# A change to a kernel

A Trainium2 kernel in Tile. Each change is traced through the code before it is run; then its result is given, and at the end why.

## The inputs

From the reference program:

~~~python
D_MODEL = 1024
BATCH = 1
SEQ = 512
DEPTH = 2
HEAD_DIM = 64
N_MIXERS = 4
HEADS_PER_MIXER = D_MODEL // (N_MIXERS * HEAD_DIM)
MIX_WIDTH = N_MIXERS * HEADS_PER_MIXER * HEAD_DIM
A_HEADS = HEADS_PER_MIXER
DILATED_BRANCHES = ((128, 1), (512, 4), (2048, 16))
B_Q_HEADS = HEADS_PER_MIXER
B_KV_HEADS = HEADS_PER_MIXER // 2
B_GROUP = B_Q_HEADS // B_KV_HEADS
B_RADIUS = 128
C_HEADS = HEADS_PER_MIXER
C_QK_DIM = HEAD_DIM // 2
C_V_DIM = HEAD_DIM
D_HEADS = HEADS_PER_MIXER
D_Q_RANK = 3 * D_MODEL // 8
D_KV_RANK = D_MODEL // 8
D_NOPE_DIM = HEAD_DIM
D_ROPE_DIM = HEAD_DIM // 2
D_V_DIM = HEAD_DIM
ROPE_THETA = 10000.0
N_ALIBI_HEADS = A_HEADS + B_Q_HEADS + C_HEADS
QUERY_BLOCK = 128
D_FF = ((8 * D_MODEL + 767) // 768) * 256
A_IN = 3 * A_HEADS * HEAD_DIM
B_IN = (B_Q_HEADS + 2 * B_KV_HEADS) * HEAD_DIM
C_IN = C_HEADS * (4 * C_QK_DIM + C_V_DIM)
D_IN = D_Q_RANK + D_KV_RANK + D_ROPE_DIM
IN_WIDTH = A_IN + B_IN + C_IN + D_IN
RMS_EPS = 1e-6
NEG_INF = -1e30
def setup_inputs(seed: int = 0) -> dict:
    key = jax.random.key(seed)
    ks = jax.random.split(key, 23)
    L, D = DEPTH, D_MODEL
    f32 = jnp.float32
    def dense(k, shape, fan_in, gain=1.0):
        return gain * fan_in ** -0.5 * jax.random.normal(k, shape, f32)
    def norm_gain(k, n):
        return 1.0 + 0.05 * jax.random.normal(k, (L, n), f32)
    return {
        'x': jax.random.normal(ks[0], (BATCH, SEQ, D), f32),
        'c': jax.random.normal(ks[1], (BATCH, D), f32),
        'positions': (jax.random.randint(ks[2], (BATCH, 1), 0, SEQ, dtype=jnp.int32)
                      + jnp.arange(SEQ, dtype=jnp.int32)[None, :]),
        'w_ada': dense(ks[3], (L, D, 6 * D), D, 0.5),
        'b_ada': 0.01 * jax.random.normal(ks[4], (L, 6 * D), f32),
        'g_pre_mix': norm_gain(ks[5], D),
        'g_post_mix': norm_gain(ks[6], D),
        'w_in': dense(ks[7], (L, D, IN_WIDTH), D),
        'sink_logits': 0.5 * jax.random.normal(ks[8], (L, B_Q_HEADS), f32),
        'lam_q1': LAMBDA_STD * jax.random.normal(ks[9], (L, C_QK_DIM), f32),
        'lam_k1': LAMBDA_STD * jax.random.normal(ks[10], (L, C_QK_DIM), f32),
        'lam_q2': LAMBDA_STD * jax.random.normal(ks[11], (L, C_QK_DIM), f32),
        'lam_k2': LAMBDA_STD * jax.random.normal(ks[12], (L, C_QK_DIM), f32),
        'g_diff': norm_gain(ks[13], C_V_DIM),
        'g_mla_q': norm_gain(ks[14], D_Q_RANK),
        'g_mla_kv': norm_gain(ks[15], D_KV_RANK),
        'w_uq': dense(ks[16], (L, D_Q_RANK, D_HEADS * (D_NOPE_DIM + D_ROPE_DIM)), D_Q_RANK),
        'w_ukv': dense(ks[17], (L, D_KV_RANK, D_HEADS * (D_NOPE_DIM + D_V_DIM)), D_KV_RANK),
        'w_out': dense(ks[18], (L, MIX_WIDTH, D), MIX_WIDTH),
        'g_pre_ffn': norm_gain(ks[19], D),
        'g_post_ffn': norm_gain(ks[20], D),
        'w_gate_up': dense(ks[21], (L, D, 2 * D_FF), D),
        'w_down': dense(ks[22], (L, D_FF, D), D_FF),
    }
def setup_inputs(seed=0):
    import zlib
    import numpy as np
    out = dict(_drawn_inputs(seed))
    spreads = {}
    factors = {'sink_logits': 28.072,
     'lam_q1': 8.0,
     'lam_k1': 8.0,
     'lam_q2': 2.669,
     'lam_k2': 3.662,
     'g_diff': 15.4,
     'g_mla_q': 8.0,
     'g_mla_kv': 8.0,
     'g_post_ffn': 2.863}
    for name, (base, spread) in spreads.items():
        noise = np.random.default_rng([zlib.crc32(name.encode()), seed]).standard_normal(out[name].shape)
        drawn = base * np.exp(spread * noise) if base else spread * noise
        out[name] = jnp.asarray(drawn.astype(out[name].dtype))
    for name, factor in factors.items():
        out[name] = (out[name] * factor).astype(out[name].dtype)
    return out
~~~

## The kernel

This version passes the check below. Parts that the changes do not touch are left out, as marked.

~~~python
import math
from collections import deque
from contextlib import ExitStack
import numpy as np
import concourse.bass as bass
import concourse.tile as tile
from concourse import mybir
from concourse._compat import with_exitstack
from concourse.masks import make_identity
F32 = mybir.dt.float32
F32R = mybir.dt.float32r
BF16 = mybir.dt.bfloat16
I32 = mybir.dt.int32
A = mybir.AluOpType
AF = mybir.ActivationFunctionType
AX = mybir.AxisListType
L, D, T, FF = 2, 1024, 512, 2816
KC = D // 128
NT = T // 128
NF = FF // 128
EPS = 1e-6
NEG = -1e30
SLOPES = [2.0 ** (-8.0 * j / 12.0) for j in range(1, 13)]
SL_B, SL_C, SL_A = SLOPES[0:4], SLOPES[4:8], SLOPES[8:12]
D_SCALE = 96.0 ** -0.5
NB = 48
C_BADA, C_GPM, C_GQM, C_GPF, C_GQF = 0, 48, 56, 64, 72
C_GD, C_GQ, C_GKV, C_N = 80, 81, 84, 85
K_MA, K_MB, K_SM = 0, 4 * 896, 4 * 896 + 384
K_BLK, K_CQ, K_AQ, K_BQ, K_INV = 0, 2, 4, 6, 8
K_SMALL = 24
TILES_BIAS, TILES_PT = 3, 4
LENT = 4
EARLY = 6
SOFTMAX_FIRST = 40
ADA_TICKS = (4, 4, 4, 4, 2, 2, 4)
class Pool2:
    def __init__(self, tiles):
        self.full_free = deque(tiles)
        self.half_free = deque()
        self.home = {}
    def full(self):
        return self.full_free.popleft()
    def put(self, t):
        self.full_free.append(t)
    def half(self):
        if not self.half_free:
            t = self.full_free.popleft()
            a, b = t[:, 0:512], t[:, 512:1024]
            self.home[id(a)] = (a, b, t)
            self.home[id(b)] = (b, a, t)
            self.half_free.extend((a, b))
        return self.half_free.popleft()
    def put_half(self, a):
        _, other, t = self.home[id(a)]
        for i, o in enumerate(self.half_free):
            if o is other:
                del self.half_free[i]
                del self.home[id(a)], self.home[id(other)]
                self.full_free.append(t)
                return
        self.half_free.append(a)
class Ring:
    def __init__(self, items):
        self.q = deque(items)
    def get(self):
        return self.q.popleft()
    def put(self, *xs):
        self.q.extend(xs)
def f(ap):
    return ap.bitcast(F32)
@with_exitstack
def hybrid_encoder(ctx: ExitStack, tc: tile.TileContext, x_in, c_in, pos_in, cols_in, rows_in, ktab_in, wada, wz, wst,
                   wva, wd2, wout, wgu, wdn, out):
    nc = tc.nc
    sb = ctx.enter_context(tc.tile_pool(name="sb", bufs=1))
    psp = ctx.enter_context(tc.tile_pool(name="psp", bufs=1, space=bass.MemoryType.PSUM))
    dr = ctx.enter_context(tc.tile_pool(name="dr", bufs=1, space=bass.MemoryType.DRAM))
    act, dve, pool, pe, sync = nc.scalar, nc.vector, nc.gpsimd, nc.tensor, nc.sync
    tags = {}
    def persist(name, shape, dt=F32):
        t = sb.tile(shape, dt, name=name)
        tags[id(t)] = name
        return t
    def retype(t, dt=F32):
        n = sb.tile([128, 1024], dt, name=tags[id(t)], tag=tags[id(t)])
        tags[id(n)] = tags[id(t)]
        return n
    bank = [psp.tile([128, 512], F32, name=f"bank{i}") for i in range(8)]
    hT = persist("hT", [128, 2, KC, T], F32R)
    W = Ring([persist(f"w{i}", [128, 1024], F32R) for i in range(8)])
    R = Pool2([persist(f"r{i}", [128, 1024], F32R) for i in range(NF)])
    RAW = Ring([persist(f"raw{i}", [128, 1024]) for i in range(4)])
    FS = Pool2([persist(f"f{i}", [128, 1024]) for i in range(8)])
    cact = persist("cact", [128, D])
    ident = persist("ident", [128, 128])
    kcst = persist("kcst", [128, K_SMALL])
    cols = persist("cols", [128, L, C_N])
    mod = persist("mod", [128, L, NB])
    rcol = persist("rcol", [128, 24])
    nsink = persist("nsink", [128, L * 4])
    nlam = persist("nlam", [128, L])
    pcol = persist("pcol", [128, NT])
    dcol = persist("dcol", [128, 16])
    ncol = persist("ncol", [128, 16])
    epst = persist("epst", [128, 1])
    one = persist("one", [128, 1])
    sml = persist("sml", [128, 128])
    state = {"s": 0}
    def small(n=1):
        s = state["s"]
        if s + n > 128:
            s = 0
        state["s"] = s + n
        return sml[:, s:s + n]
    x_mid = [dr.tile([T, D], F32, name=f"xmid{i}") for i in range(2 * L)]
    rows_d = [dr.tile([24, 128], F32, name=f"rowsd{i}") for i in range(2 * L)]
    tab_d = dr.tile([128, 6, T], F32, name="tabd")
    bias_d = dr.tile([128, 16, T], F32, name="biasd")
    rms_d = [dr.tile([24, 128], F32, name=f"rmsd{i}") for i in range(L)]
    den_d = [dr.tile([8, 128], F32, name=f"dend{i}") for i in range(6 * L)]
    tok_d = dr.tile([128, 256], F32, name="tokd")
    def dram_ap(t, offset, ap):
        a = t[:] if not isinstance(t, bass.AP) else t
        return bass.AP(tensor=a.tensor, offset=a.offset + offset, ap=ap)
    make_identity(nc, ident)
    dve.memset(epst[:], EPS)
    dve.memset(one[:], 1.0)
    sync.dma_start(cact[:], dram_ap(c_in, 0, [[0, 128], [1, D]]))
    todo = deque()
    def tick(n):
        for _ in range(n):
            if todo:
                todo.popleft()()
    def load_unit(src, w=1024, on_pool=False, tiles=None):
        raw = RAW.get()
        hi, lo = tiles or (W.get(), W.get())
        sync.dma_start(raw[:, :w], src)
        act.activation(hi[:, :w], raw[:, :w], AF.Copy)
        if on_pool:
            pool.tensor_tensor(lo[:, :w // 2], raw[:, :w // 2], f(hi[:, :w // 2]), A.subtract)
            dve.tensor_tensor(lo[:, w // 2:w], raw[:, w // 2:w], f(hi[:, w // 2:w]), A.subtract)
        else:
            dve.tensor_tensor(lo[:, :w], raw[:, :w], f(hi[:, :w]), A.subtract)
        RAW.put(raw)
        return hi, lo
    def free_unit(u):
        W.put(*u)
    def mm3(ps, a, b, start, stop):
        pe.matmul(ps, a[0], b[0], start=start, stop=False)
        pe.matmul(ps, a[0], b[1], start=False, stop=False)
        pe.matmul(ps, a[1], b[0], start=False, stop=stop)
    def hk(kc, lo, hi):
        return hT[:, 0, kc, lo:hi], hT[:, 1, kc, lo:hi]
    def gemm_z(ps, unit, lo=0, hi=T):
        for kc in range(KC):
            s = slice(kc * 128, kc * 128 + 128)
            mm3(ps[:, lo:hi], (unit[0][:, s], unit[1][:, s]), hk(kc, lo, hi), kc == 0, kc == KC - 1)
    def split(hi, lo, src):
        act.activation(hi, src, AF.Copy)
        dve.tensor_tensor(lo, src, f(hi), A.subtract)
    def ada_chunk(l, e):
        raw = RAW.get()
        sync.dma_start(raw[:], wada[l, e])
        dve.scalar_tensor_tensor(raw[:], raw[:], 1.0, cact[:], A.mult, A.mult, accum_out=mod[:, l, e:e + 1])
        RAW.put(raw)
    def col(l, c, n=8):
        return cols[:, l, c:c + n]
    def modcol(l, part):
        return mod[:, l, part * 8:part * 8 + 8]
    def add_bias(l, part):
        dve.tensor_tensor(modcol(l, part), modcol(l, part), col(l, C_BADA + part * 8), A.add)
    def make_rows(idx, ps, gate, pre):
        l, part, g = gate
        add_bias(l, part)
        dve.tensor_tensor(rcol[:, 0:8], modcol(l, part), col(l, g), A.mult)
        if pre:
            l, psc, psh, g = pre
            add_bias(l, psc)
            add_bias(l, psh)
            dve.scalar_tensor_tensor(rcol[:, 8:16], modcol(l, psc), 1.0, col(l, g), A.add, A.mult)
            dve.tensor_copy(rcol[:, 16:24], modcol(l, psh))
        n = 24 if pre else 8
        cols_to_rows(rcol[:, 0:n], n, rows_d[idx], ps)
    def rsqrt_col(ss, n):
        r = small()
        act.activation(r, ss, AF.Sqrt, bias=epst[:], scale=1.0 / n)
        dve.reciprocal(r, r)
        return r
    def rsqrt_cols(v, n):
        y, t = small(n), small(n)
        dve.tensor_scalar(y.bitcast(I32), v.bitcast(I32), -0.5, float(0x5F3759DF), A.mult, A.add)
        dve.tensor_scalar(v, v, -0.5, None, A.mult)
        for _ in range(4):
            dve.tensor_tensor(t, y, y, A.mult)
            dve.tensor_tensor(t, t, v, A.mult)
            dve.scalar_tensor_tensor(y, t, 1.5, y, A.add, A.mult)
        return y
    def cols_to_rows(c, n, d, ps):
        tmp = RAW.get()
        pe.transpose(ps[0:n, 0:128], c, ident[:])
        act.activation(tmp[0:n, 0:128], ps[0:n, 0:128], AF.Copy)
        sync.dma_start(d[0:n, :], tmp[0:n, 0:128])
        RAW.put(tmp)
    def boundary_start(idx, src, pre):
        st = {"idx": idx, "src": src, "pre": pre}
        names = ("G", "S", "H") if pre else ("G",)
        for i, nme in enumerate(names):
            st[nme] = FS.full()
            sync.dma_start(st[nme][:], dram_ap(rows_d[idx], i * D, [[0, 128], [1, D]]))
        st["scr"] = FS.half()
        st["junk"] = st["scr"][:, 0:256].bitcast(BF16)
        st["own"] = [FS.full() for _ in range(min(4, len(FS.full_free)))]
        st["raw"] = [RAW.get(), RAW.get()]
        st["ring"] = Ring(st["own"] + st["raw"] + ([cact] if idx else []))
        return st
    def boundary_end(st):
        for nme in ("G", "S", "H") if st["pre"] else ("G",):
            FS.put(st[nme])
        for t in st["own"]:
            FS.put(t)
        RAW.put(*st["raw"])
        FS.put_half(st["scr"])
# ... lines 224 to 227 left out
        ss = small(4)
# ... lines 229 to 254 left out
        def transposed():
            for e in range(2):
                for k in range(4):
                    pe.transpose(y[e][:, k * 128:k * 128 + 128], yt[:, e * 512 + k * 128:e * 512 + k * 128 + 128], ident[:])
                src = y[e][:].rearrange("p (k t) -> p k t", k=4)
                split(hT[:, 0, e * 4:e * 4 + 4, rows], hT[:, 1, e * 4:e * 4 + 4, rows], src)
            st["ring"].put(yt)
        st[t] = transposed
    BS, BT, BO, BG = Ring(bank[0:2]), Ring(bank[2:4]), Ring(bank[6:8]), Ring(bank[4:6])
    env = {}
    def evac(ps, scale, lo=None):
        raw = RAW.get()
        hi = raw[:, 0:512].bitcast(F32R)
        lo = raw[:, 512:1024].bitcast(F32R) if lo is None else lo
        act.activation(hi, ps[:], AF.Copy, scale=scale)
        dve.scalar_tensor_tensor(lo, ps[:], scale, f(hi), A.mult, A.subtract)
        return raw, hi, lo
    def evac_q(ps, scale):
        q = q0, q1 = R.half(), R.half()
        raw, hi, lo = evac(ps, scale)
        for dst, src in ((q0[0:64], hi[0:64]), (q0[64:128], lo[0:64]), (q1[0:64], lo[64:128]), (q1[64:128], hi[64:128])):
            sync.dma_start(f(dst), f(src))
        RAW.put(raw)
        return q
    def evac_k(ps):
        k, kl = (R.half(), R.half()), R.half()
        raw, hi, _ = evac(ps, 1.0, kl)
        for g in range(2):
            for h in range(2):
                sync.dma_start(f(k[g][h * 64:h * 64 + 64]), f(hi[g * 64:g * 64 + 64]))
        RAW.put(raw)
        return k, kl
    def evac_k_shared(ps):
        k, kls = (R.half(), R.half()), (R.half(), R.half())
        raw, hi, lo = evac(ps, 1.0)
        for dst, src in ((k, hi), (kls, lo)):
            for g in range(2):
                for h in range(2):
                    sync.dma_start(f(dst[g][h * 64:h * 64 + 64]), f(src[g * 64:g * 64 + 64]))
        RAW.put(raw)
        return k, kls
    fst = {"steps": deque(), "tiles": 1, "k": 0, "n": 0, "done": 0}
    def fill_with(steps, tiles):
        fill_rest()
        fst.update(steps=deque(steps), tiles=tiles, k=0, n=len(steps), done=0)
    def fill_rest():
        while fst["steps"]:
            fst["steps"].popleft()()
    def fill_tile():
        fst["k"] += 1
        while fst["steps"] and fst["done"] < fst["n"] * fst["k"] / fst["tiles"]:
            fst["done"] += 1
            fst["steps"].popleft()()
    def z_steps(unit, use, cuts=4, done=None):
        st = {}
        def part(a, b):
            def run():
                if a == 0:
                    st["u"], st["ps"] = unit(), BG.get()
                u, ps = st["u"], st["ps"]
                for kc in range(a, b):
                    s = slice(kc * 128, kc * 128 + 128)
                    mm3(ps[:], (u[0][:, s], u[1][:, s]), hk(kc, 0, T), kc == 0, kc == KC - 1)
                if b == KC:
                    done(u)
                    BG.put(ps)
                    use(ps)
# ... lines 322 to 324 left out
    def stacks4(xy, q):
        res = []
        for g in range(4):
            s = R.half()
            for c in range(2):
                src = f(xy[g * 32:g * 32 + 32, :])
                ap = [src.ap[0], [1, 1024]] if q else [src.ap[0], [0, 2], [1, 512]]
                sync.dma_start(f(s[c * 64:c * 64 + 64]), bass.AP(tensor=src.tensor, offset=src.offset + (0 if q else c * 512), ap=ap))
            res.append(s)
        return res
    def split32(ps_ap, scale):
        xy = W.get()
        act.activation(xy[:, 0:512], ps_ap, AF.Copy, scale=scale)
        dve.scalar_tensor_tensor(xy[:, 512:1024], ps_ap, scale, f(xy[:, 0:512]), A.mult, A.subtract)
        return xy
    def scores64(ps, w, q, k, kl, odd, i, ks, last=True):
        qa = q[odd][:, i * 128:i * 128 + 128]
        hr = slice(odd * 64, odd * 64 + 64)
        pe.matmul(ps[:, :w], qa, k[odd][:, ks], start=True, stop=False)
        pe.matmul(ps[:, :w], qa[hr], kl[hr, ks], start=False, stop=last)
    def key_range(kind, i):
        if kind == "B":
            return max(0, i - 1), min(NT, i + 2)
        return 0, NT
    def softmax(kind, l, h, i, S, w, ks):
        with tc.high_priority(offset=SOFTMAX_FIRST):
            P = env["P"].get()
# ... lines 352 to 372 left out
    def softmax_diff(l, h, i, qs, ks_):
        with tc.high_priority(offset=SOFTMAX_FIRST):
            PP = env["PP"].get()
            nm, r = small(2), small()
            den = (dcol[:, h * 4 + i:h * 4 + i + 1], small())
            for m in range(2):
                S = BS.get()
# ... lines 380 to 388 left out
    def attn_head(kind, l, h, score, vap):
        O = BO.get()
        for half in range(2):
# ... lines 392 to 394 left out
            for i in (2 * half, 2 * half + 1):
                a, b = key_range(kind, i)
                w, ks = (b - a) * 128, slice(a * 128, b * 128)
                if kind == "C":
                    PP = softmax_diff(l, h, i, *score)
                    P = PP[:, 0:512]
                else:
                    S = BS.get()
                    score(S, w, h, i, ks)
                    P = softmax(kind, l, h, i, S, w, ks)
# ... lines 405 to 414 left out
                def dst(p):
                    return p[:].rearrange("p (k q) -> p k q", q=256)[:, a - k0:b - k0, qs]
# ... lines 417 to 428 left out
        return O
    def pair_out(O0, O1, m=None):
        m = FS.half() if m is None else m
        act.activation(m[0:64], O0[64:128], AF.Copy)
        dve.tensor_tensor(m[0:64], O0[0:64], m[0:64], A.add)
        act.activation(m[64:128], O1[0:64], AF.Copy)
        dve.tensor_tensor(m[64:128], O1[64:128], m[64:128], A.add)
        BO.put(O0, O1)
        return m
    def store_mix(chunk, m, free=True):
        r = R.full()
        split(r[:, 0:512], r[:, 512:1024], m)
        if free:
            FS.put_half(m)
        env["mix"][chunk] = r
    def norm_steps(d, p, chunk, m):
        st = {}
        def rows():
            ps = BT.get()
            r = ncol[:, p * 8:p * 8 + 8]
            dve.reciprocal(r, r)
            cols_to_rows(r, 8, d, ps)
            BT.put(ps)
            raw = RAW.get()
            for j in range(2):
                sync.dma_start(raw[j * 64:j * 64 + 64, 0:512], dram_ap(d, j * 512, [[0, 64], [1, 512]]))
            st["raw"] = raw
        def divide():
            raw = st["raw"]
            pool.tensor_tensor(m, m, raw[:, 0:512], A.mult)
            RAW.put(raw)
            store_mix(chunk, m)
        return [rows, divide]
    def half_of(kts):
        return lambda kt, h: kts[kt][:, h * 128:h * 128 + 128]
    def v_hilo(dst, src):
        d = dst.rearrange("p (h two c) -> p h two c", two=2, c=64)
        s = src.rearrange("p (h c) -> p h c", c=64)
        split(d[:, :, 0, :], d[:, :, 1, :], s)
# ... lines 468 to 483 left out
    def bias_a(i, pair):
        b = RAW.get()
        o = K_MA + 2 * pair * 896 + 384 - 128 * i
        sync.dma_start(b[:].rearrange("p (h s) -> p h s", h=2), ktab_in[:, o:o + 1792].rearrange("p (h s) -> p h s", h=2)[:, :, 0:512])
        for j in range(2):
            pool.tensor_tensor(b[:, j * 512:j * 512 + 512], b[:, j * 512:j * 512 + 512], env["nd"][i], A.add)
        sync.dma_start(bias_d[:, i * 4 + 2 * pair:i * 4 + 2 * pair + 2, :], b[:].rearrange("p (h s) -> p h s", h=2))
        RAW.put(b)
    def angles():
        tmp = retype(R.full())
        w = NT * 16
        N, AN, Q = (tmp[:, i * w:i * w + w] for i in range(3))
        P4 = AN.rearrange("p (t c) -> p t c", c=16)
        inv = kcst[:, K_INV:K_INV + 16]
        for t in range(NT):
            dve.tensor_scalar(P4[:, t, :], inv, pcol[:, t:t + 1], None, A.mult)
        dve.tensor_scalar(N, AN, 1.0 / (2.0 * math.pi), 12582912.0, A.mult, A.add)
        dve.tensor_scalar(N, N, 12582912.0, None, A.subtract)
        for c in (-6.28125, -1.93500518798828125e-3, -3.0199159819567e-7):
            dve.scalar_tensor_tensor(AN, N, c, AN, A.mult, A.add)
        dve.tensor_scalar(N, AN, math.pi / 2, None, A.add)
        dve.tensor_scalar(Q, N, math.pi, -2.0 * math.pi, A.is_gt, A.mult)
        dve.tensor_tensor(Q, Q, N, A.add)
        PI = 3.1415925
# ... lines 508 to 511 left out
        W4 = retype(W.get())
        full = W4[:].rearrange("p (s t g c) -> p s t g c", s=2, g=8, c=16)
        for g in range(8):
            pool.tensor_scalar(full[:, 0, :, g, :], Q.rearrange("p (t c) -> p t c", c=16), 1.0, 1.0, A.mult, A.mult)
            pool.tensor_scalar(full[:, 1, :, g, :], P4, 1.0 if g % 2 else -1.0, 1.0, A.mult, A.mult)
        R.put(retype(tmp, F32R))
        return W4
    def angles_out(W4):
        tok = W4[:].rearrange("p (s t c) -> p s t c", s=2, c=128)
        for j in range(2):
# ... lines 522 to 525 left out
            b = RAW.get()
            act.activation(b[:, 0:512], ps[:], AF.Copy)
            BG.put(ps)
            sync.dma_start(tab_d[:, 4 + j, :], b[:, 0:512])
            RAW.put(b)
        W.put(retype(W4, F32R))
    def mixer(l, tile2=None):
# ... lines 533 to 537 left out
        got = {}
        def load_next():
            k = queue.popleft()
            src = {"z": wz, "e": wd2, "v": wva}[k[0]][l, k[1]] if k[0] != "o" else wout[l, 0, k[1]]
            ready[k] = load_unit(src, 1024, True)
        def prefetch():
            while queue and len(W.q) >= 2 + env["reserve"]:
                load_next()
        def take(*k):
            while k not in ready:
                load_next()
            return ready.pop(k)
        def done(u):
            free_unit(u)
            prefetch()
        VC = [R.half() for _ in range(NT)]
        VBt = [R.half() for _ in range(2)]
        VB = [VBt[t // 2][:, (t % 2) * 256:(t % 2) * 256 + 256] for t in range(NT)]
        def st_cols(j):
            return slice(j * 128, j * 128 + 128)
        def z_part(ps, u, j, kc, a=0, b=T):
            mm3(ps[:, a:b], (u[0][:, st_cols(j)], u[1][:, st_cols(j)]), hk(kc, a, b), kc == 0, kc == KC - 1)
        def v_part(ps, u, t, kc):
            s = slice(512, 960)
            mm3(ps[:, 0:448], hk(kc, t * 128, t * 128 + 128), (u[0][:, s], u[1][:, s]), kc == 0, kc == KC - 1)
        if l == 0:
            zb, vb = bank[0:4], bank[4:8]
            us = [load_unit(wst[l, kc], 960) for kc in range(3)]
            for kc in range(KC):
                start0(kc)
                for j in range(4):
                    z_part(zb[j], us[kc], j, kc)
                for t in range(NT):
                    v_part(vb[t], us[kc], t, kc)
                free_unit(us[kc])
                if kc + 3 < KC:
                    us.append(load_unit(wst[l, kc + 3], 960))
            order = range(8)
            for _ in range(LENT):
                R.put(retype(RAW.get(), F32R))
        else:
            zb, vb = [bank[i] for i in (0, 4, 1, 5)], [bank[i] for i in (2, 6, 3, 7)]
            us = env.pop("us") + [load_unit(wst[l, kc], 960, True) for kc in range(EARLY, KC)]
            for half in range(2):
                for j in range(4):
                    for kc in range(KC):
                        z_part(zb[j], us[kc], j, kc, half * 256, half * 256 + 256)
                    if half == 0 and j == 0:
                        tile2(0)[0][2]()
                if half == 0:
                    tile2(0)[0][3]()
                    boundary_end(tile2(0)[0])
                for t in (2 * half, 2 * half + 1):
                    for kc in range(KC):
                        v_part(vb[t], us[kc], t, kc)
            for kc in range(KC):
                if kc >= EARLY:
                    free_unit(us[kc])
                else:
                    R.put(us[kc][0])
                    R.put(us[kc][1])
            order = [0, 4, 1, 5, 2, 6, 3, 7]
        prefetch()
        bk = [bank[i] for i in order]
        BG.q, BS.q, BT.q, BO.q = deque(bk[0:2]), deque(bk[2:4]), deque(bk[4:6]), deque(bk[6:8])
        def c_q(p):
            def use(ps):
                xy = split32(ps[:], kcst[:, K_CQ + p:K_CQ + p + 1])
                got["cq", p] = stacks4(xy, True)
                W.put(xy)
            return use
        def c_k(p):
            def use(ps):
                xy = split32(ps[:], 1.0)
                got["ck", p] = stacks4(xy, False)
                W.put(xy)
            return use
        def unit(*k):
            return lambda: take(*k)
# ... lines 617 to 621 left out
        for t in range(NT):
            v_hilo(VC[t], vb[t][:, 0:256])
            v_hilo(VB[t], vb[t][:, 320:448])
            act.activation(kr[:, t * 64:t * 64 + 64], vb[t][:, 256:320], AF.Copy)
        cfp = [retype(R.full()) for _ in range(2)]
        cf = [t[:, j * 512:j * 512 + 512] for t in cfp for j in range(2)]
        def cf_use(j):
            return lambda ps: act.activation(cf[j], ps[:], AF.Copy)
        if l == 0:
            env["nd"] = tables()
            ang = angles()
        def c_attn(p, qk):
            Os = [attn_head("C", l, 2 * p + j, qk, half_of(VC)) for j in range(2)]
            for s in qk[0] + qk[1]:
                R.put_half(s)
            return Os
        lam_init = 0.8 - 0.6 * math.exp(-0.3 * l)
        def cf_squares(p):
            def run():
                if p == 0:
                    got["cfv"] = small(16)
                v = FS.half()
                ps = BG.get()
                act.activation(v, ms[p], AF.Square)
                for i in range(NT):
                    pe.matmul(ps[:, i * 2:i * 2 + 2], v[:, i * 128:i * 128 + 128], kcst[:, K_BLK:K_BLK + 2], start=True, stop=True)
                c = slice(p * 8, p * 8 + 8)
                d = dcol[:, c]
                dve.scalar_tensor_tensor(d, d, EPS, d, A.mult, A.mult)
                dve.scalar_tensor_tensor(got["cfv"][:, c].rearrange("p (j i) -> p i j", j=2), ps[:, 0:8].rearrange("p (i j) -> p i j", j=2),
                                         1.0 / 64, d.rearrange("p (j i) -> p i j", j=2), A.mult, A.add)
                BG.put(ps)
                FS.put_half(v)
            return run
        def cf_root():
            y = rsqrt_cols(got["cfv"], 16)
            ps = BG.get()
            cols_to_rows(y, 16, rms_d[l][8:24], ps)
            BG.put(ps)
            w = got["cf"] = retype(W.get())
            for h in range(4):
                o = (h % 2) * 64
                sync.dma_start(w[o:o + 64, (h // 2) * 512:(h // 2) * 512 + 512], dram_ap(rms_d[l], (8 + 4 * h) * 128, [[0, 64], [1, 512]]))
            got["gd"] = small()
            dve.tensor_scalar(got["gd"], col(l, C_GD, 1), 1.0 - lam_init, None, A.mult)
        def cf_norm(p):
            def run():
                m = ms[p]
                dve.scalar_tensor_tensor(m, m, got["gd"], got["cf"][:, p * 512:p * 512 + 512], A.mult, A.mult)
                store_mix(4 + p, m, False)
                if p:
                    R.put(retype(msp, F32R))
                    W.put(retype(got["cf"], F32R))
                    env["reserve"] = 1
                    prefetch()
            return run
# ... lines 678 to 697 left out
        def dc_root():
            y = rsqrt_cols(got["dcv"], 8)
            ps = BG.get()
            cols_to_rows(y, 8, rms_d[l], ps)
            BG.put(ps)
            w = got["dc"] = retype(W.get())
            sync.dma_start(w[:], dram_ap(rms_d[l], 0, [[0, 128], [1, 1024]]))
# ... lines 705 to 722 left out
        def wkv(s, n):
            u2 = ready["e", 1]
            return u2[0][:, 512 + s:512 + s + n], u2[1][:, 512 + s:512 + s + n]
        def d_k(p):
            def run():
                ps = BG.get()
                ckv = cn[3]
                mm3(ps[:], wkv(p * 128, 128), (ckv[:, 0:512], ckv[:, 512:1024]), True, True)
                a, b = evac_k(ps)
                BG.put(ps)
                kk.append(a)
                kl.append(b)
            return run
# ... lines 736 to 750 left out
        def q_chunk(s):
            ps = BG.get()
            for kc in range(3):
                c = cn[kc]
                u, o = (ready["e", 0], kc * 512) if kc < 2 else (ready["e", 1], 0)
                w = u[0][:, o + s:o + s + 128], u[1][:, o + s:o + s + 128]
                mm3(ps[:], w, (c[:, 0:512], c[:, 512:1024]), kc == 0, kc == 2)
            return ps
        def d_q(p):
            def run():
                got["dq", p] = q_chunk(p * 128)
                if p:
                    for u in range(3):
                        R.put(cn[u])
                    free_unit(take("e", 0))
                    for j in range(2):
                        qq.append(evac_q(got["dq", j], D_SCALE))
                        BG.put(got["dq", j])
                    prefetch()
            return run
# ... lines 771 to 829 left out
        def d_score(S, w, h, i, ks):
            p = h // 2
            scores64(S, w, qq[p], kk[p], kl[p], h % 2, i, ks, last=False)
            pe.matmul(S[:, :w], qr[h][:, i * 128:i * 128 + 128], got["ksr"], start=False, stop=True)
        def d_pair(p):
            O = [attn_head("D", l, 2 * p + j, d_score, half_of(VD)) for j in range(2)]
            m = pair_out(*O)
            for t in (*qq[p], *kk[p], kl[p], qr[2 * p], qr[2 * p + 1]):
                R.put_half(t)
            return norm_steps(den_d[6 * l + 4 + p], p, 6 + p, m)
# ... lines 840 to 863 left out
        VA = []
        def a_q(p):
            def use(ps):
                got["aq", p] = evac_q(ps, kcst[:, K_AQ + p:K_AQ + p + 1])
            return use
        def a_k(p):
            def use(ps):
                got["ak", p] = evac_k(ps)
            return use
        def b_q(p):
            def use(ps):
                got["bq", p] = evac_q(ps, kcst[:, K_BQ + p:K_BQ + p + 1])
            return use
        def b_k(ps):
            got["bk"] = evac_k_shared(ps)
        def a_attn(p, q, k, kl):
            def a_score(S, w, h, i, ks):
                scores64(S, w, q, k, kl, h % 2, i, ks)
            O = [attn_head("A", l, 2 * p + j, a_score, half_of(VA)) for j in range(2)]
            for t in (*q, *k, kl):
                R.put_half(t)
            return norm_steps(den_d[6 * l + p], p, p, pair_out(*O))
        def zs(u, use):
            return z_steps(unit("z", u), use, done=done)
        def mixed(*lists):
            return [x for _, _, x in sorted(((i + 0.5) / len(a), n, x) for n, a in enumerate(lists) for i, x in enumerate(a))]
# ... lines 890 to 893 left out
        def c_pair(p):
            O = c_attn(p, (got["cq", p], got["ck", p]))
            pair_out(*O, ms[p])
        def mask_b():
            maskB = FS.half()
            sync.dma_start(maskB[:, 0:384], ktab_in[:, K_MB:K_MB + 384])
            for i in range(NT):
                a, b = key_range("B", i)
                s = slice(a * 128, b * 128)
                o = a * 128 - i * 128 + 128
                pool.tensor_tensor(env["nd"][i][:, s], env["nd"][i][:, s], maskB[:, o:o + (b - a) * 128], A.add)
            FS.put_half(maskB)
# ... lines 906 to 916 left out
        def b_pair(p):
            k, kls = got["bk"]
            q = got["bq", p]
            def b_score(S, w, h, i, ks):
                qa = q[h % 2][:, i * 128:i * 128 + 128]
                pe.matmul(S[:, :w], qa, k[p][:, ks], start=True, stop=False)
                pe.matmul(S[:, :w], qa, kls[p][:, ks], start=False, stop=True)
            O = [attn_head("B", l, 2 * p + j, b_score, lambda kt, h: VB[kt][:, (h // 2) * 128:(h // 2) * 128 + 128])
                 for j in range(2)]
            for t in (*q, k[p], kls[p]):
                R.put_half(t)
            return norm_steps(den_d[6 * l + 2 + p], p, 2 + p, pair_out(*O))
# ... lines 929 to 940 left out
        for _ in range(2):
# ... lines 942 to 969 left out
    def y_mm(ps, a, u, t, first, last):
        s = slice(t * 128, t * 128 + 128)
        for j in range(2):
            mm3(ps[:], (a[j][:, s], a[j][:, 512 + t * 128:640 + t * 128]),
                (u[0][:, j * 512:j * 512 + 512], u[1][:, j * 512:j * 512 + 512]), first and j == 0, last and j == 1)
    def out_banks():
        g, s, t, o = (list(x.q) for x in (BG, BS, BT, BO))
        return [(g[0], t[0]), (g[1], t[1]), (s[0], o[0]), (s[1], o[1])]
    def out_gemm(l, yb, st, rows, tile_done, preload):
        mix = env["mix"]
        kps = [2, 0, 1, 3]
        def pair(kp):
            return mix[2 * kp], mix[2 * kp + 1]
# ... lines 983 to 1007 left out
        for _ in range(2):
            FS.put(retype(R.full()))
    def down_gemm(l, a, tile2):
        nk, tail = NF // 2, 4
        held = []
        for e in range(2):
            for n in range(nk):
                u = load_unit(wdn[l, e, n])
                if e and n >= nk - tail:
                    held.append((n, u))
                    continue
                for t in range(NT):
                    y_mm(bank[4 * e + t], (a[2 * n], a[2 * n + 1]), u, t, n == 0, n == nk - 1)
                free_unit(u)
        if l + 1 < L:
            for j in range(2 * (nk - tail)):
                R.put(a.pop(j))
            env["us"] = [load_unit(wst[l + 1, kc], 960, True, (R.full(), R.full())) for kc in range(EARLY)]
        for t in range(NT):
            for n, u in held:
                y_mm(bank[4 + t], (a[2 * n], a[2 * n + 1]), u, t, False, n == nk - 1)
            boundary_tile(*tile2(t))
            if t >= 2 and l + 1 < L:
                tile2(0)[0][t - 2]()
        for _, u in held:
            free_unit(u)
    def ffn(l, yb, st, us, rows, tile2):
        banks = Ring([b for y in yb for b in y])
        a = {}
        def finish(j, pg, pu):
            sg = FS.half()
            act.activation(sg, pg[:], AF.Silu)
            dve.tensor_tensor(sg, sg, pu[:], A.mult)
            a[j] = R.full()
            split(a[j][:, 0:512], a[j][:, 512:1024], sg)
            FS.put_half(sg)
            banks.put(pg, pu)
        early = len(us)
        us = [(*us[j], banks.get(), banks.get()) for j in range(early)]
        for half in range(2):
            for n, (ug, uu, pg, pu) in enumerate(us):
                gemm_z(pg, ug, half * 256, half * 256 + 256)
                if half == 0 and n == 0:
                    st[2]()
                gemm_z(pu, uu, half * 256, half * 256 + 256)
            if half == 0:
                st[3]()
                boundary_end(st)
        for j, (ug, uu, pg, pu) in enumerate(us):
            finish(j, pg, pu)
            free_unit(ug)
            free_unit(uu)
        for j in range(early, NF):
            pg, pu = banks.get(), banks.get()
            ug = load_unit(wgu[l, j, 0])
            gemm_z(pg, ug)
            free_unit(ug)
            uu = load_unit(wgu[l, j, 1])
            gemm_z(pu, uu)
            free_unit(uu)
            finish(j, pg, pu)
            tick(3 if j > early else 0)
        tick(len(todo))
        ps = banks.get()
        rows(ps)
        banks.put(ps)
        down_gemm(l, a, tile2)
        for t in a.values():
            R.put(t)
    sync.dma_start(kcst[:], ktab_in[:, K_SM:K_SM + K_SMALL])
    sync.dma_start(cols[:], cols_in)
    for _ in range(LENT):
        RAW.put(retype(R.full()))
    rw = FS.half()
    sync.dma_start(rw[:, 0:L * 132], dram_ap(rows_in, 0, [[0, 128], [1, L * 132]]))
    dve.tensor_scalar(nsink[:], rw[:, 0:L * 4], -1.0, None, A.mult)
    for l in range(L):
        b = L * 4 + l * 128
        lam_init = 0.8 - 0.6 * math.exp(-0.3 * l)
        e = small(2)
        for j in range(2):
            o = b + j * 64
            dve.tensor_tensor_reduce(rw[:, o:o + 32], rw[:, o:o + 32], rw[:, o + 32:o + 64], 1.0, 0.0, A.mult, A.add,
                                     e[:, j:j + 1])
        act.activation(e, e, AF.Exp)
        dve.tensor_tensor(e[:, 0:1], e[:, 1:2], e[:, 0:1], A.subtract)
        dve.tensor_scalar(nlam[:, l:l + 1], e[:, 0:1], -lam_init, None, A.add)
    FS.put_half(rw)
    act.activation(cact[:], cact[:], AF.Silu)
    xs = [FS.full() for _ in range(NT)]
    for t in range(NT):
        sync.dma_start(xs[t][:], x_in[t * 128:t * 128 + 128, :])
    junk = RAW.get()
    for t in range(NT):
        ss = small(2)
        for e in range(2):
            act.activation(junk[:, e * 512:e * 512 + 512], xs[t][:, e * 512:e * 512 + 512], AF.Square, accum_out=ss[:, e:e + 1])
        s1 = small()
        dve.tensor_tensor(s1, ss[:, 0:1], ss[:, 1:2], A.add)
        r = rsqrt_col(s1, D)
        dve.tensor_scalar(xs[t][:], xs[t][:], r, None, A.mult)
        for k in range(KC):
            pe.transpose(bank[k][:, t * 128:t * 128 + 128], xs[t][:, k * 128:k * 128 + 128], ident[:])
    RAW.put(junk)
    xT = [FS.half() for _ in range(KC)]
    for k in range(KC):
        act.activation(xT[k], bank[k][:], AF.Copy)
    for t in range(NT):
        FS.put(xs[t])
    def start0(k):
        ada_chunk(0, 8 + k)
        ada_chunk(0, k)
        sc, sh = mod[:, 0, 8 + k:9 + k], mod[:, 0, k:k + 1]
        dve.tensor_tensor(sc, sc, col(0, C_BADA + 8 + k, 1), A.add)
        dve.tensor_tensor(sh, sh, col(0, C_BADA + k, 1), A.add)
        s = small()
        dve.scalar_tensor_tensor(s, sc, 1.0, col(0, C_GPM + k, 1), A.add, A.mult)
        act.activation(hT[:, 0, k, :], xT[k], AF.Identity, bias=sh, scale=s)
        act.activation(xT[k], xT[k], AF.Identity, bias=sh, scale=s)
        dve.tensor_tensor(hT[:, 1, k, :], xT[k], f(hT[:, 0, k, :]), A.subtract)
        FS.put_half(xT[k])
    for e in range(16, 40):
        todo.append(lambda e=e: ada_chunk(0, e))
    src = x_in
    for l in range(L):
        mixer(l, tile2 if l else None)
        yb = out_banks()
        dst = x_mid[2 * l]
        st = {}
        def rows1():
            make_rows(2 * l, yb[3][1], (l, 2, C_GQM), (l, 4, 3, C_GPF))
            st.update(boundary_start(2 * l, src, True))
        def tile1(t):
            boundary_tile(st, t, yb[t], dst)
        us = []
        out_gemm(l, yb, st, rows1, tile1, lambda: us.extend((load_unit(wgu[l, j, 0]), load_unit(wgu[l, j, 1])) for j in range(2)))
        for e in range(40, 48):
            if l == 0:
                todo.append(lambda e=e: ada_chunk(0, e))
        if l + 1 < L:
            for e in range(48):
                todo.append(lambda e=e: ada_chunk(l + 1, e))
        last = l + 1 == L
        src2, src = dst, out if last else x_mid[2 * l + 1]
        st2 = {}
        def tile2(t, l=l, src2=src2, src=src, st2=st2, last=last):
            if not st2:
                st2.update(boundary_start(2 * l + 1, src2, not last))
            return st2, t, (bank[t], bank[4 + t]), src
        ffn(l, yb, st, us, lambda ps: make_rows(2 * l + 1, ps, (l, 5, C_GQF), None if last else (l + 1, 1, 0, C_GPM)), tile2)
def _columns(v):
    return np.ascontiguousarray(v.reshape(-1, 128).T)
def _table():
    t = np.zeros((128, K_SM + K_SMALL), np.float32)
    p = np.arange(128)[:, None]
    d = p - (np.arange(896)[None, :] - 384)
    n = (np.abs(d) <= 64).astype(int) + ((d % 4 == 0) & (np.abs(d) <= 256)) + (d % 16 == 0)
    for h in range(4):
        t[:, K_MA + h * 896:K_MA + h * 896 + 896] = np.where(n > 0, np.log(np.maximum(n, 1)) / SL_A[h], NEG)
    d = p - (np.arange(384)[None, :] - 128)
    t[:, K_MB:K_MB + 384] = np.where(np.abs(d) <= 128, 0.0, NEG)
    s = t[:, K_SM:]
    s[:, K_BLK:K_BLK + 2] = (p // 64) == np.arange(2)[None, :]
    s[:, K_INV:K_INV + 16] = np.power(np.float32(10000.0), -np.arange(16, dtype=np.float32) / np.float32(16))
    for pair in range(2):
# ... lines 1173 to 1176 left out
def _chunk(w, c):
    w = w[:, c]
    return w.reshape(-1, 128, w.shape[1]).transpose(1, 0, 2).reshape(128, -1)
def _prepare(x, c, positions, w_ada, b_ada, g_pre_mix, g_post_mix, w_in, sink_logits, lam_q1, lam_k1, lam_q2, lam_k2,
# ... lines 1181 to 1183 left out
    ins["cols"] = np.stack([np.concatenate(
        [_columns(v[l]) for v in (b_ada, g_pre_mix, g_post_mix, g_pre_ffn, g_post_ffn)]
        + [np.tile(g_diff[l], 2)[:, None], _columns(g_mla_q[l]), _columns(g_mla_kv[l])], axis=1) for l in range(L)], axis=1)
# ... lines 1187 to 1192 left out
    st = np.concatenate([1280 + r(128), 1536 + r(128), 1408 + r(128), 1664 + r(128), 1792 + r(256), kr,
                         np.roll(kr, 16), 1152 + r(128)])
    ins["wst"] = w_in[:, :, st].reshape(L, KC, 128, 960)
    ins["wva"] = np.stack([np.stack([_chunk(w_in[l][u * 512:u * 512 + 512], 512 + r(256)) for u in range(2)]) for l in range(L)])
    qn = np.concatenate([h * 96 + r(64) for h in range(4)])
# ... lines 1198 to 1202 left out
    def halves(w):
        k = w.shape[1] // 256
        return w.reshape(L, k, 2, 128, 2, 512).transpose(0, 4, 1, 3, 2, 5).reshape(L, 2, k, 128, 1024)
# ... lines 1206 to 1209 left out
def kernel(**inputs):
# ... lines 1211 to 1214 left out
    for name, a in _prepare(**{k: np.asarray(v) for k, v in inputs.items()}).items():
        arrays[f"in_{name}_dram"] = a
        args.append(nc.dram_tensor(f"in_{name}_dram", a.shape, mybir.dt.from_np(a.dtype), kind="ExternalInput").ap())
    args.append(nc.dram_tensor("out_0_dram", (T, D), F32, kind="ExternalOutput").ap())
# ... lines 1219 to 1223 left out
~~~

## The check

Each version is built for the chip and then run in the instruction-level simulator with its race detector on. The run must end, and the outputs must be finite and agree with the reference within bounds. A version can fail by a data race, a semaphore race, a deadlock, NaN or inf, wrong values, a read of memory that it has not written, or a refusal by the build. The simulator fills memory that was never written with NaN and refuses most reads of bytes that still belong to an earlier tile. Tile gives a tile its slot at its first write; tiles of one tag take their slots in the order in which the code first writes them, while other ready work may be reordered; a deadlock over slots is found when the kernel is built. The race detector takes semaphore waits and drains, with what follows from them, as order. Queue order serves between TensorE's matmuls and transposes, except in the row-tile case below; on another engine it does not order a compute instruction's write after an earlier compute instruction's read, whatever the distance. It also counts as data races, when nothing orders them, two engines on one PSUM bank and 32-partition quadrant, reads included; two matmuls from different row tiles of one tiling mode into one bank and quadrant; and two Pool instructions in which different Q7 cores both read or both write the same 16 partitions, the cores being counted from each operand's start partition. A wait on an engine's compute instruction covers its earlier compute instructions. Most reads of SBUF or PSUM bytes last written under another tensor's name are refused, padding included.

## Change 1, to the kernel above

~~~diff
--- before.py
+++ after.py
@@ -123,10 +123,14 @@
     def dram_ap(t, offset, ap):
         a = t[:] if not isinstance(t, bass.AP) else t
         return bass.AP(tensor=a.tensor, offset=a.offset + offset, ap=ap)
+    xs = [FS.full() for _ in range(NT)]
+    for t in range(NT):
+        sync.dma_start(xs[t][:], x_in[t * 128:t * 128 + 128, :])
+    act.dma_start(cact[:], dram_ap(c_in, 0, [[0, 128], [1, D]]))
+    act.dma_start(cols[:], cols_in)
     make_identity(nc, ident)
     dve.memset(epst[:], EPS)
     dve.memset(one[:], 1.0)
-    sync.dma_start(cact[:], dram_ap(c_in, 0, [[0, 128], [1, D]]))
     todo = deque()
     def tick(n):
         for _ in range(n):
@@ -562,16 +566,20 @@
             mm3(ps[:, 0:448], hk(kc, t * 128, t * 128 + 128), (u[0][:, s], u[1][:, s]), kc == 0, kc == KC - 1)
         if l == 0:
             zb, vb = bank[0:4], bank[4:8]
-            us = [load_unit(wst[l, kc], 960) for kc in range(3)]
+            us, ahead = [], 2
+            for kc in range(ahead):
+                start0(kc)
+                us.append(load_unit(wst[l, kc], 960))
             for kc in range(KC):
-                start0(kc)
+                if kc + ahead < KC:
+                    start0(kc + ahead)
+                    us.append(load_unit(wst[l, kc + ahead], 960))
                 for j in range(4):
                     z_part(zb[j], us[kc], j, kc)
                 for t in range(NT):
                     v_part(vb[t], us[kc], t, kc)
                 free_unit(us[kc])
-                if kc + 3 < KC:
-                    us.append(load_unit(wst[l, kc + 3], 960))
+            small_inputs()
             order = range(8)
             for _ in range(LENT):
                 R.put(retype(RAW.get(), F32R))
@@ -1074,34 +1082,32 @@
         down_gemm(l, a, tile2)
         for t in a.values():
             R.put(t)
-    sync.dma_start(kcst[:], ktab_in[:, K_SM:K_SM + K_SMALL])
-    sync.dma_start(cols[:], cols_in)
+    def small_inputs():
+        sync.dma_start(kcst[:], ktab_in[:, K_SM:K_SM + K_SMALL])
+        rw = FS.half()
+        sync.dma_start(rw[:, 0:L * 132], dram_ap(rows_in, 0, [[0, 128], [1, L * 132]]))
+        dve.tensor_scalar(nsink[:], rw[:, 0:L * 4], -1.0, None, A.mult)
+        for l in range(L):
+            b = L * 4 + l * 128
+            lam_init = 0.8 - 0.6 * math.exp(-0.3 * l)
+            e = small(2)
+            for j in range(2):
+                o = b + j * 64
+                dve.tensor_tensor_reduce(rw[:, o:o + 32], rw[:, o:o + 32], rw[:, o + 32:o + 64], 1.0, 0.0, A.mult, A.add,
+                                         e[:, j:j + 1])
+            act.activation(e, e, AF.Exp)
+            dve.tensor_tensor(e[:, 0:1], e[:, 1:2], e[:, 0:1], A.subtract)
+            dve.tensor_scalar(nlam[:, l:l + 1], e[:, 0:1], -lam_init, None, A.add)
+        FS.put_half(rw)
     for _ in range(LENT):
         RAW.put(retype(R.full()))
-    rw = FS.half()
-    sync.dma_start(rw[:, 0:L * 132], dram_ap(rows_in, 0, [[0, 128], [1, L * 132]]))
-    dve.tensor_scalar(nsink[:], rw[:, 0:L * 4], -1.0, None, A.mult)
-    for l in range(L):
-        b = L * 4 + l * 128
-        lam_init = 0.8 - 0.6 * math.exp(-0.3 * l)
-        e = small(2)
-        for j in range(2):
-            o = b + j * 64
-            dve.tensor_tensor_reduce(rw[:, o:o + 32], rw[:, o:o + 32], rw[:, o + 32:o + 64], 1.0, 0.0, A.mult, A.add,
-                                     e[:, j:j + 1])
-        act.activation(e, e, AF.Exp)
-        dve.tensor_tensor(e[:, 0:1], e[:, 1:2], e[:, 0:1], A.subtract)
-        dve.tensor_scalar(nlam[:, l:l + 1], e[:, 0:1], -lam_init, None, A.add)
-    FS.put_half(rw)
     act.activation(cact[:], cact[:], AF.Silu)
-    xs = [FS.full() for _ in range(NT)]
-    for t in range(NT):
-        sync.dma_start(xs[t][:], x_in[t * 128:t * 128 + 128, :])
     junk = RAW.get()
     for t in range(NT):
         ss = small(2)
-        for e in range(2):
-            act.activation(junk[:, e * 512:e * 512 + 512], xs[t][:, e * 512:e * 512 + 512], AF.Square, accum_out=ss[:, e:e + 1])
+        lo, hi = slice(0, 512), slice(512, 1024)
+        act.activation(junk[:, lo], xs[t][:, lo], AF.Square, accum_out=ss[:, 0:1])
+        dve.scalar_tensor_tensor(junk[:, hi], xs[t][:, hi], 1.0, xs[t][:, hi], A.mult, A.mult, accum_out=ss[:, 1:2])
         s1 = small()
         dve.tensor_tensor(s1, ss[:, 0:1], ss[:, 1:2], A.add)
         r = rsqrt_col(s1, D)
@@ -1110,18 +1116,25 @@
             pe.transpose(bank[k][:, t * 128:t * 128 + 128], xs[t][:, k * 128:k * 128 + 128], ident[:])
     RAW.put(junk)
     xT = [FS.half() for _ in range(KC)]
-    for k in range(KC):
-        act.activation(xT[k], bank[k][:], AF.Copy)
-    for t in range(NT):
-        FS.put(xs[t])
+    badd = small(8)
+    def first_tiles():
+        dve.tensor_scalar(badd, col(0, C_BADA + 8), 1.0, None, A.add)
+        for k in range(KC):
+            if k % 2:
+                dve.tensor_copy(xT[k], bank[k][:])
+            else:
+                act.activation(xT[k], bank[k][:], AF.Copy)
+        for t in range(NT):
+            FS.put(xs[t])
     def start0(k):
         ada_chunk(0, 8 + k)
         ada_chunk(0, k)
         sc, sh = mod[:, 0, 8 + k:9 + k], mod[:, 0, k:k + 1]
-        dve.tensor_tensor(sc, sc, col(0, C_BADA + 8 + k, 1), A.add)
+        s = small()
+        dve.scalar_tensor_tensor(s, sc, badd[:, k:k + 1], col(0, C_GPM + k, 1), A.add, A.mult)
         dve.tensor_tensor(sh, sh, col(0, C_BADA + k, 1), A.add)
-        s = small()
-        dve.scalar_tensor_tensor(s, sc, 1.0, col(0, C_GPM + k, 1), A.add, A.mult)
+        if k == 0:
+            first_tiles()
         act.activation(hT[:, 0, k, :], xT[k], AF.Identity, bias=sh, scale=s)
         act.activation(xT[k], xT[k], AF.Identity, bias=sh, scale=s)
         dve.tensor_tensor(hT[:, 1, k, :], xT[k], f(hT[:, 0, k, :]), A.subtract)
~~~

### Trace

1. Hunks in order.
 - Hunk 1: takes `xs` (four FS tiles) and loads them at the start; `cact` and `cols` are now loaded on the ACT queue.
 - Hunk 2: the layer-0 loop runs `start0` two chunks ahead, with 2 then 3 units in W; `small_inputs()` is called after the loop.
 - Hunk 3: the kcst, rw, nsink and nlam setup moves into `small_inputs`; half of the sum of squares goes to VectorE.
 - Hunk 4: adds `badd = small(8)` and `first_tiles()`, which writes `badd`, evacuates the banks into xT and returns xs; `start0` uses `badd` and calls `first_tiles` when k is 0.

2. Hunk 1, FS and queues. FS has 8 tiles f0..f7, and xs takes f0..f3. Nothing in setup takes an FS tile before `xT = [FS.half() for _ in range(KC)]`, which takes 8 halves, so f4..f7. All 8 are then out, and no further FS request comes before `first_tiles` runs `FS.put(xs[t])`. In the mixer's l == 0 branch, `small_inputs` asks for `FS.half()` after the eight `FS.put_half(xT[k])` and after the xs returns, so it finds a tile. The Trainium skill's DMA page puts ACT-issued DMAs on the hardware path, so a plain load from `act` is legal. `cact` is written before `act.activation(cact[:], cact[:], AF.Silu)`, and `cols` before its first reader. Closed.

3. Hunk 2, the W and RAW counts. W has 8 tiles. Before the loop, kc=0 and 1 take 4. Trip kc=0: `start0(2)` and unit 2 make 6 out, then the matmuls on us[0], then a free leaves 4. Trip kc=3: unit 5 enters and unit 3 leaves. Trip kc=5: `kc + ahead` = 7 < 8, the last load. Trips 6 and 7 load nothing and free down to 0. `us[kc]` always exists, since index kc was appended two trips earlier. RAW holds 4 plus `LENT` = 8, and each borrower returns its tile at once. hT chunk kc is written by `start0(kc)` before `z_part(..., kc)` reads it. Closed.

4. Hunk 2, PSUM. zb and vb are banks 0..7, which also hold the transposes of x. Their readers are the evacuations in `first_tiles`, traced inside `start0(0)` and so before the first `z_part`. The matmul writes therefore come after those reads in the dependency tracking. VectorE and ScalarE each read whole, different banks (odd and even k). Closed by `if k == 0: first_tiles()` standing ahead of every `z_part`.

5. Hunk 3, moved reads. Who reads kcst, nsink and nlam before `small_inputs`? The printed layer-0 loop body touches none of them: `z_part` and `v_part` use hT and units; `start0` uses mod, cols, badd and xT. The first printed kcst users are `c_q`, `angles` and similar, which come after. Lines 533 to 537 are left out, so nothing is claimed of them. The tile names are unchanged.

6. Hunk 3, the VectorE square. `dve.scalar_tensor_tensor(junk[:, hi], xs[t][:, hi], 1.0, xs[t][:, hi], ..., accum_out=ss[:, 1:2])` has two SBUF inputs starting in partition 0, an immediate scalar and fp32 throughout. It is the same form as `ada_chunk`. junk is written on disjoint columns by ACT and DVE. Both columns of `ss` are written before `s1` is formed. Legal.

7. Hunk 4, columns of sml. Count the `small` calls from the start: `small_inputs` no longer runs early, so the x loop is first. Each t takes small(2), small(1) and, in `rsqrt_col`, small(1): four columns, hence 0..15 for four trips. `badd = small(8)` takes columns 16..23. The eight `start0` calls take 24..31, and `small_inputs` takes 32..35. The ring does not wrap (limit 128), so `badd` is not overwritten while live. By the same count, nobody has written columns 16..23 before `badd`.

8. Hunk 4, who writes `badd` before its first read? The only writer is `dve.tensor_scalar(badd, col(0, C_BADA + 8), 1.0, None, A.add)`, the first line of `first_tiles`. Run `start0(0)`: `ada_chunk(0, 8)`, `ada_chunk(0, 0)`, then `s = small()` (column 24), then `dve.scalar_tensor_tensor(s, sc, badd[:, k:k+1], ...)`, which reads column 16. Next comes the `sh` add, and only then `if k == 0: first_tiles()`, which writes columns 16..23. So the k=0 read precedes the only write in the traced order. `first_tiles` has no other caller, and `badd = small(8)` itself only slices.

9. Could scheduling save it? The dependency is recorded in code order: the read comes first and the write becomes a write-after-read, so the write is held behind the read on every schedule. Could earlier contents save it? By step 7, columns 16..23 were untouched, and sml is a persistent tile with its own name, already given its slot by the `ss` writes. The bytes are the simulator's NaN fill. The pointer scalar for chunk 0 is therefore unwritten memory; if it were let through, `s` would be NaN, `hT[:, 0, 0, :]` would be NaN, and with it every z bank.

10. Later trips: `start0(1)` reads column 17, written by then, and k=7 reads column 23, also written. The formula `(sc + (b + 1)) * g` matches the old `((sc + b) + 1) * g` up to rounding. Is the old in-place biased `sc` needed elsewhere? In the printed code layer 0's part 1 is read only here: `make_rows` uses parts 2, 4, 3 and 5 of layer 0 and parts 1 and 0 of layer 1. So only k=0 is at fault.

11. Weighing. Steps 2 to 7 close. Step 8 is certain on every schedule: VectorE reads sml column 16, never written, as an operand of the first `start0`. The read of unwritten memory is met first, and NaN spreading into hT and the outputs would be its consequence. Forecast: the run fails at the read of never-written memory, with a NaN report as the lesser alternative.

Verdict before the run: it reads memory that it has not written, or goes out of bounds (chance of passing: 3 in 100).

### Result

The version read memory that it had not written, or went out of bounds.

~~~text
RuntimeError: Attempt to read data for sbuf tensor sml_127 (id: 54) accessed memory that's uninitialized
~~~

## Trying a fix

Step 8 already found this: `sml_127` is the tile `sml`, and the unwritten bytes are column 16, `badd[:, 0:1]`, read in `start0(0)` before `first_tiles` writes it. The write must precede that read; directly after `badd = small(8)`, it serves all eight `start0` calls.

~~~diff
--- before.py
+++ after.py
@@ -1118,6 +1118,6 @@
     xT = [FS.half() for _ in range(KC)]
     badd = small(8)
+    dve.tensor_scalar(badd, col(0, C_BADA + 8), 1.0, None, A.add)
     def first_tiles():
-        dve.tensor_scalar(badd, col(0, C_BADA + 8), 1.0, None, A.add)
         for k in range(KC):
             if k % 2:
~~~

The write of columns 16..23 now precedes every `start0`, so each scalar read is ordered after it, and `cols` is loaded earlier still. No tile or `small` column is added, and `first_tiles` keeps its place ahead of the first `z_part`. The risk left is a fault hidden by the early stop, such as a left-out line that reads `kcst`, `nsink` or `nlam` before `small_inputs`. The printed order makes that unlikely. Chance of passing: 90 in 100.

The patched version passed the check.

The pass confirms the cause: the same line, written once just after `badd = small(8)`, stops the refusal, and nothing else changed. The patch cures the fault. It gives up no part of the change and adds only the order that the data needs, a write before its eight reads. The run passes the hunks together and proves none of them alone. The patched version was not run on a chip.

## Why change 1 failed

The deciding rule is the check's refusal of never-written memory, together with the order in which the code is traced: a read traced before the write is not made to wait for it. Before the change these lines were safe because `start0` took the constant as the immediate 1.0 and formed the scale only from `mod` and `cols`, both written earlier.

A chip would be harmed too (not run): column 16 would hold leftover SBUF bytes, and the result becomes the scale `s` of chunk 0 in `act.activation(hT[:, 0, k, :], ...)`, so one of the eight chunks of layer 0's input would be wrong.

The trace in hindsight. Step 8 decided it. Step 7's recount holds: 16 columns for the x loop, 16 to 23 for `badd`, 24 to 31 for the eight `start0` calls, 32 to 35 for `small_inputs`. Step 3's W counts hold as well. Step 5 itself notes that lines 533 to 537 are left out; the patched version, which differs from the failing one only in where `badd` is written, passed with the moved setup in place. The same pass bears out steps 2 to 4 and 6 as far as the check sees. The NaN spread in step 9 was not run, since the read was refused first.

To carry over. When a change hoists a constant into a shared scratch column and defers other work into a helper called on the first trip, check that the constant's write is traced before the first trip's read, not inside the helper that runs after it.
